# A change to a kernel

A Trainium2 kernel in Tile for eight cores. Each change is traced through the code before it is run; then its result is given, and at the end why.

## The inputs

From the reference program:

~~~python
D_MODEL = 1024
BATCH = 1
SEQ = 1024
DEPTH = 1
HEAD_DIM = 64
MIX_WIDTH = D_MODEL
A_HEADS = (MIX_WIDTH // 2) // HEAD_DIM
A_KV_HEADS = 2
A_GROUP = A_HEADS // A_KV_HEADS
B_HEADS = (MIX_WIDTH // 2) // HEAD_DIM
WINDOW = 128
BLOCK = 128
D_FF = 4 * D_MODEL
EPS = 1e-6
A_Q_W = A_HEADS * HEAD_DIM
A_KV_W = A_KV_HEADS * HEAD_DIM
B_W = B_HEADS * HEAD_DIM
IN_SPLITS = tuple(np.cumsum([A_Q_W, A_KV_W, A_KV_W, B_W, B_W, B_W]).tolist())
IN_WIDTH = A_Q_W + 2 * A_KV_W + 3 * B_W + B_HEADS
kernel_name = "hybrid_swa_sinks_fox_sqrelu"
_drawn_inputs = setup_float32
def setup_float32(seed: int = 0) -> dict:
    key = jax.random.key(0)
    ks = jax.random.split(key, 14)
    f32 = jnp.float32
    x = jax.random.normal(ks[0], (BATCH, SEQ, D_MODEL), f32)
    attn_norm_g = 1.0 + 0.02 * jax.random.normal(ks[1], (D_MODEL,), f32)
    w_in = jax.random.normal(ks[2], (D_MODEL, IN_WIDTH), f32) * D_MODEL ** -0.5
    b_forget = 2.0 + 0.5 * jax.random.normal(ks[3], (B_HEADS,), f32)
    q_norm_a = 1.0 + 0.02 * jax.random.normal(ks[4], (HEAD_DIM,), f32)
    k_norm_a = 1.0 + 0.02 * jax.random.normal(ks[5], (HEAD_DIM,), f32)
    sink_logits = 0.5 * jax.random.normal(ks[6], (A_HEADS,), f32)
    q_norm_b = 1.0 + 0.02 * jax.random.normal(ks[7], (HEAD_DIM,), f32)
    k_norm_b = 1.0 + 0.02 * jax.random.normal(ks[8], (HEAD_DIM,), f32)
    w_out = jax.random.normal(ks[9], (MIX_WIDTH, D_MODEL), f32) * MIX_WIDTH ** -0.5
    mlp_norm_g = 1.0 + 0.02 * jax.random.normal(ks[10], (D_MODEL,), f32)
    w_up = jax.random.normal(ks[11], (D_MODEL, D_FF), f32) * D_MODEL ** -0.5
    w_down = jax.random.normal(ks[12], (D_FF, D_MODEL), f32) * D_FF ** -0.5
    return {"x": x, "attn_norm_g": attn_norm_g, "w_in": w_in, "b_forget": b_forget,
            "q_norm_a": q_norm_a, "k_norm_a": k_norm_a, "sink_logits": sink_logits,
            "q_norm_b": q_norm_b, "k_norm_b": k_norm_b, "w_out": w_out,
            "mlp_norm_g": mlp_norm_g, "w_up": w_up, "w_down": w_down}
def setup_float32(seed=0):
    import zlib
    import numpy as np
    out = dict(_drawn_inputs(seed))
    spreads = {}
    factors = {'attn_norm_g': 4.898,
     'q_norm_a': 8.0,
     'k_norm_a': 8.0,
     'q_norm_b': 8.0,
     'k_norm_b': 8.0,
     'mlp_norm_g': 8.97,
     'sink_logits': 8.0}
    for name, (base, spread) in spreads.items():
        noise = np.random.default_rng([zlib.crc32(name.encode()), seed]).standard_normal(out[name].shape)
        drawn = base * np.exp(spread * noise) if base else spread * noise
        out[name] = __import__('jax').numpy.asarray(drawn.astype(out[name].dtype))
    for name, factor in factors.items():
        out[name] = (out[name] * factor).astype(out[name].dtype)
    return out
def setup_inputs():
    return {k: jnp.asarray(v).astype(jnp.bfloat16) for k, v in setup_float32(0).items()}
~~~

## The kernel

This version passes the check below. Lines that stand in the diff are not repeated here, as marked.

~~~python
import ml_dtypes
import numpy as np
import concourse.bass as bass
import concourse.tile as tile
from concourse import mybir
from concourse.kernels.custom_comms.operand import DstId, get_peer_info, remote_transfer
from concourse.libnrt import PhysicalAddress, logical_to_physical_core_id
F32 = mybir.dt.float32
BF = mybir.dt.bfloat16
FP = mybir.dt.float16
ALU = mybir.AluOpType
ACT = mybir.ActivationFunctionType
AX = mybir.AxisListType
P = 128
NB = 8
GROUPS = [list(range(8))]
NEG = -1.0e30
EPS = 1e-6
MANUAL = {mybir.EngineType.PE, mybir.EngineType.Activation, mybir.EngineType.DVE}
def input_shard_spec():
    return {}
def core_on_chip(arm, r):
    lg = arm.logical - arm.logical % 8 + r
    return PhysicalAddress.from_phys(logical_to_physical_core_id(lg, arm.node_id_4), node_id=arm.node_id_4)
def split_mask(mask):
    bits = [1 << b for b in range(16) if mask >> b & 1]
    n = len(bits) // 8
    return [sum(bits[g * n : (g + 1) * n]) for g in range(8)]
def tables():
    q = np.arange(P)[:, None]
    k = np.arange(P)[None, :]
    ident = np.eye(P, dtype=np.float32)
    causal = np.where(k <= q, 0.0, NEG).astype(np.float32)
    tri = (q <= k).astype(np.float32)
    ones = np.ones((P, P), np.float32)
    cst = np.concatenate([ident, causal, causal.T, tri, ones], 1)
    ab = np.zeros((8, P, 4 * P), np.float32)
    for h in range(8):
        s = 2.0 ** -(h + 1)
        diag = np.where(k <= q, -s * (q - k), NEG)
        prev = np.where(k > q, -s * (q + P - k), NEG)
        ab[h] = np.concatenate([prev, diag, prev.T, diag.T], 1)
    return cst.astype(ml_dtypes.bfloat16), ab.astype(ml_dtypes.bfloat16)
def kernel(tc, ins, outs):
# ... lines 45 to 50 stand in the diff
    x = ins["x"][0]
    w_in = ins["w_in"].rearrange("(c p) e -> p c e", p=P)
    w_out = ins["w_out"]
    w_up = ins["w_up"].rearrange("(c p) e -> p c e", p=P)
    w_down = ins["w_down"].rearrange("(c p) e -> p c e", p=P)
    out = outs[0][0]
    nc.scalar.preload_act_table_set("natural_log_exp_and_others")
    from contextlib import ExitStack
    with ExitStack() as st:
        cp = st.enter_context(tc.sbuf_pool(name="const", bufs=1))
        wp = st.enter_context(tc.sbuf_pool(name="wts", bufs=1))
        sp = st.enter_context(tc.sbuf_pool(name="work", bufs=2))
        ps = st.enter_context(tc.psum_pool(name="ps", bufs=1))
        xlo = wp.tile([P, 4, 1024], BF, name="xlo", tag="xlo")
        xhi = wp.tile([P, 4, 1024], BF, name="xhi", tag="wd1_2")
        xb = [(xlo if i < 4 else xhi)[:, i % 4, :] for i in range(NB)]
        cst = cp.tile([P, 5 * P], BF, name="cst")
# ... lines 68 to 77 stand in the diff
            for g in range(3):
# ... lines 79 to 97 stand in the diff
        sb = cp.tile([P, 2], BF, name="sb")
        for o, n in enumerate(("sink_logits", "b_forget")):
# ... lines 100 to 105 stand in the diff
        xown = cp.tile([P, 1024], BF, name="xown")
        nc.sync.dma_start(
            out=xown[:],
            in_=x.rearrange("(i r a) d -> r i a d", i=8, r=8)[bass.ds(pid_s, 1)].rearrange("o i a d -> (o i) a d"),
        )
        wo = wp.tile([P, 8, 1024], BF, name="wo")
        for j in range(4):
            for z in range(2):
                nc.sync.dma_start(
                    out=wo[64 * z : 64 * z + 64, 2 * j : 2 * j + 2, :],
                    in_=w_out[z * 512 + j * 128 : z * 512 + (j + 1) * 128, :].rearrange("(r p) e -> p r e", p=64),
                )
        wu = [wp.tile([P, 8, 512], BF, name=f"wu{j}", tag=f"wu{j}") for j in range(8)]
        for j in range(8):
            for c in range(0, 8, 2):
                nc.sync.dma_start(
                    out=wu[j][:, c : c + 2, :], in_=w_up[:, c : c + 2, j * 512 : (j + 1) * 512]
                )
        wd = [[wp.tile([P, 8, 512], BF, name=f"wd{h}_{j}", tag=f"wd{h}_{j}") for j in range(4)] for h in range(2)]
        for h in range(2):
            for j in range(4):
                for c in range(0, 8, 2):
                    nc.sync.dma_start(
                        out=wd[h][j][:, c : c + 2, :],
                        in_=w_down[:, j * 8 + c : j * 8 + c + 2, h * 512 : (h + 1) * 512],
                    )
        man = tc.manual_schedule(engines=MANUAL)
        st.enter_context(man)
        epsb = cp.tile([P, 1], F32, name="epsb")
# ... lines 135 to 145 stand in the diff
        idf = cp.tile([P, P], FP, name="idf")
        nc.vector.tensor_copy(idf[:], idb)
        g1f = cp.tile([P, 8], F32, name="g1f")
        nc.vector.tensor_copy(g1f[:], g1[:])
        win = cp.tile([P, 8, 385], FP, name="win", tag="win")
        def scale_win(cs):
            for c in cs:
                if c % 2 == 0:
                    nc.vector.tensor_scalar(
                        out=win[:, c, :], in0=wraw[:, c, 0:385], scalar1=g1f[:, c : c + 1], scalar2=None, op0=ALU.mult
                    )
                else:
                    nc.scalar.activation(
                        out=win[:, c, :], in_=wraw[:, c, 0:385], func=ACT.Copy, scale=g1f[:, c : c + 1]
                    )
        cmask = cst[:, P : 3 * P]
        tro = cp.tile([P, 2 * P], FP, name="tro")
        nc.gpsimd.tensor_copy(tro[:], cst[:, 3 * P : 5 * P])
        tri = tro[:, 0:P]
        ones = tro[:, P : 2 * P]
        sbf = cp.tile([P, 2], F32, name="sbf")
        nc.gpsimd.tensor_copy(sbf[:], sb[:])
        g2f = cp.tile([P, 8], F32, name="g2f")
        nc.gpsimd.tensor_copy(g2f[:], g2[:])
        tsrc = [cp.tile([P, 4, P], FP, name=f"tsrc{i}") for i in range(3)]
        maug = [cp.tile([P, 2, P], FP, name=f"maug{i}") for i in range(2)]
        es = [cp.tile([P, 2], F32, name=f"es{i}") for i in range(2)]
# ... lines 173 to 178 stand in the diff
        spsum = cp.tile([P, 1], F32, name="spsum")
        nc.gpsimd.memset(spsum[:], 0.0)
        recv = [cp.tile([64, 8, P], BF, name=f"recv{h}") for h in range(2)]
        S = {}
        R = {}
        def Tmm(i):
            S[i] = dict(tp=ps.tile([P, 8, P], BF, name="tp", tag="tp"))
            for c in range(8):
# ... lines 187 to 206 stand in the diff
        def J2(i):
            xT, sqx, pj = S[i]["xT"], S[i]["sqx"], S[i]["pj"]
# ... lines 209 to 259 stand in the diff
            nc.vector.scalar_tensor_tensor(
                out=spl[:], in0=b["z"][:], scalar=0.0, in1=b["a"][:], op0=ALU.min, op1=ALU.subtract
            )
            b["hl"] = hl = sp.tile([P, 4], FP, name="hl", bufs=3)
            nc.vector.tensor_copy(hl[:, 0:1], spl[:])
            nc.vector.tensor_tensor(out=hl[:, 1:2], in0=spl[:], in1=hl[:, 0:1], op=ALU.subtract)
            if i > 0:
                nc.gpsimd.tensor_copy(hl[:, 2:3], spsum[:])
                nc.gpsimd.tensor_tensor(out=hl[:, 3:4], in0=spsum[:], in1=hl[:, 2:3], op=ALU.subtract)
            nc.gpsimd.tensor_tensor(out=spsum[:], in0=spsum[:], in1=spl[:], op=ALU.add)
        def C(i):
            hl = S[i]["hl"]
            c1 = R["acc"][:, 130:131]
            nc.tensor.matmul(c1, tri, hl[:, 0:1], start=True, stop=False)
            nc.tensor.matmul(c1, tri, hl[:, 1:2], start=False, stop=(i == 0))
# ... lines 275 to 280 stand in the diff
            )
            nc.vector.scalar_tensor_tensor(
# ... lines 283 to 298 stand in the diff
            return [blks[a : a + 4] for a in range(0, len(blks), 4)], lo
        def S1(i, between=None):
            t0 = slice(i * P, (i + 1) * P)
            chs, lo = chunks(i)
# ... lines 303 to 322 stand in the diff
                        e = nA + len(bl)
                        nc.tensor.matmul(
                            s[:, (e - 1) * P : e * P], idb, cmask[:, 0:P], start=False, stop=True
                        )
                if nA:
                    nc.vector.reduce_max(mx[:, 3:4], s[:, 0 : nA * P], axis=AX.X)
                if bl:
                    nc.vector.reduce_max(mx[:, ci : ci + 1], s[:, nA * P : (nA + len(bl)) * P], axis=AX.X)
                    mb.append(ci)
                if ci == 0 and between:
                    between()
            mg = maug[i % 2]
            if len(mb) > 1:
                nc.vector.reduce_max(mx[:, mb[0] : mb[0] + 1], mx[:, mb[0] : mb[-1] + 1], axis=AX.X)
            nc.vector.tensor_scalar(
                out=mg[:, 1, 64:65], in0=mx[:, 3:4], scalar1=sbf[:, 0:1], scalar2=-1.0 / 64, op0=ALU.max, op1=ALU.mult
            )
            nc.vector.tensor_scalar(
                out=mg[:, 0, 64:65], in0=mx[:, mb[0] : mb[0] + 1], scalar1=-1.0 / 64, scalar2=None, op0=ALU.mult
            )
            S[i]["mg"] = mg
        def ES(i):
            nc.scalar.activation(
# ... lines 346 to 364 stand in the diff
                        nc.tensor.matmul(
# ... lines 366 to 376 stand in the diff
                S[i]["s2"].append((s, ch))
        def EX(i, ci):
# ... lines 379 to 385 stand in the diff
        def PV(i):
            lo = 0 if i > 0 else 1
            pt = S[i]["p"]
            acc = R["acc"][:, 0:130].rearrange("p (g d) -> p g d", g=2)
            for s in range(lo, 2):
                nc.tensor.matmul(acc[:, 0, :], pt["A", s], vab[:, i - 1 + s, 1, :], start=(s == lo), stop=(s == 1))
            for j in range(i + 1):
                nc.tensor.matmul(acc[:, 1, :], pt["B", j], vab[:, j, 0, :], start=(j == 0), stop=(j == i))
            return acc
        def PN(i, acc):
            den = sp.tile([P, 2], F32, name="den")
            nc.vector.tensor_tensor(out=den[:], in0=acc[:, :, 64], in1=es[i % 2][:], op=ALU.add)
            nc.vector.reciprocal(den[:], den[:])
            mix = sp.tile([P, 2, 64], BF, name="mix")
            nc.vector.tensor_tensor(
                out=mix[:], in0=acc[:, :, 0:64], in1=den[:].unsqueeze(2).broadcast_to([P, 2, 64]), op=ALU.mult
            )
            del S[i]
            return mix
        def OPT(h):
            rT = ps.tile([P, 8, 64], BF, name="rT", tag="tp")
            for r in range(8):
                nc.tensor.transpose(rT[:, r, :], recv[h][:, r, :], idb[0:64, 0:64])
            mT = sp.tile([P, 8, 64], BF, name=f"mT{h}", tag="mT")
            nc.vector.tensor_copy(mT[:], rT[:])
            R["mT", h] = mT
        def OP(h, parts, tag, bufs):
            mT = R["mT", h]
            hs = slice(h * 64, h * 64 + 64)
            n = 8 // parts
            for z in range(parts):
                po = ps.tile([P, n, 64], F32, name="po", tag=tag, bufs=bufs)
                cs = slice(z * n, z * n + n)
                for c in range(n):
                    w = slice((z * n + c) * P, (z * n + c + 1) * P)
                    nc.tensor.matmul(po[:, c, :], xown[:, w], idb[:, hs], start=True, stop=False)
                    for r in range(8):
                        nc.tensor.matmul(po[:, c, :], wo[:, r, w], mT[:, r, :], start=False, stop=(r == 7))
                nc.vector.tensor_tensor(
                    out=R["hT"][:, h, cs, :], in0=po[:], in1=g2f[:, cs].unsqueeze(2).broadcast_to([P, n, 64]),
                    op=ALU.mult,
                )
# ... lines 428 to 434 stand in the diff
                        pu[:, f, :], wu[j][:, c, f * P : (f + 1) * P], R["hT"][:, h, c, :],
                        start=(c == 0), stop=(c == 7),
                    )
            rl = sp.tile([P, 4, 64], F32, name="rl", tag="rl", bufs=2)
            nc.scalar.activation(out=rl[:], in_=pu[:], func=ACT.Relu)
            nc.vector.scalar_tensor_tensor(
                out=R["hid"][:, j, :, h * 64 : h * 64 + 64], in0=pu[:], scalar=0.0, in1=rl[:],
                op0=ALU.max, op1=ALU.mult,
# ... lines 443 to 449 stand in the diff
            ssp = ps.tile([P, 512], F32, name="ssp", tag="acc")
            for c in range(8):
                nc.tensor.matmul(ssp[:, 0:1], R["sqT"][:, c, :], onesb[:], start=(c == 0), stop=(c == 7))
            r2 = sp.tile([P, 1], F32, name="r2")
            nc.vector.tensor_scalar(
                out=r2[:], in0=ssp[:, 0:1], scalar1=1.0 / 1024, scalar2=EPS, op0=ALU.mult, op1=ALU.add
            )
            nc.vector.reciprocal(r2[:], r2[:])
            R["r2"] = r2
        def send(i, acc):
            mix = PN(i, acc)
            h = i // 4
            incs[h] += cc.remote_dma_broadcast_einops(
                recv[h][16 * (i % 4) : 16 * (i % 4) + 16, :, :],
                mix[:].rearrange("p g d -> p (g d)"),
                remote_sem=cc.sems[h],
                rearrange="R (S a) f -> S a R f",
# ... lines 467 to 473 stand in the diff
            with tc.collective(replica_groups=GROUPS, shared_outs=[recv[0][:], recv[1][:]], sems=2) as cc:
                incs = [0, 0]
                Tmm(0)
                Tev(0)
# ... lines 478 to 492 stand in the diff
                        R["un"] += 1
# ... lines 494 to 527 stand in the diff
                        R["x1T"] = mid[:, 1, :].rearrange("p (c t) -> p c t", c=8)
                        R["sqT"] = mid[:, 2, :].rearrange("p (c t) -> p c t", c=8)
# ... lines 530 to 541 stand in the diff
                        S2(s - 3)
                        for ci in range(3):
                            EX(s - 3, ci)
# ... lines 545 to 556 stand in the diff
                        X1()
            tail = R["tail"]
            every = [wp.tile([P, 2, 8, 256], BF, name=f"every{h}", tag=f"wu{h}") for h in range(2)]
            for e in every:
# ... lines 561 to 567 stand in the diff
                            R["hid"][:, fb // 4, fb % 4, :],
                            wd[q // 2][fb // 8][:, fb % 8, (q % 2) * 256 : (q % 2) * 256 + 256],
                            start=(fb == 0), stop=(fb == 31),
                        )
                    yq = tail[:, 1, q * 256 : (q + 1) * 256]
                    nc.vector.scalar_tensor_tensor(
                        out=yq, in0=pd[:, 0:256], scalar=R["r2"][:], in1=tail[:, 0, q * 256 : (q + 1) * 256],
                        op0=ALU.mult, op1=ALU.add,
                    )
                    ev = every[q // 2][:, q % 2]
                    for arm in tc.SwitchCoreId([mybir.EngineType.Pool]):
                        rank = arm.logical % 8
                        base = core_on_chip(arm, 0)
                        peer = get_peer_info(arm.pa, base)
                        masks = split_mask(peer.peer_dma_mask)
                        c2.remote_dma_fused([
                            remote_transfer(
                                dst_ids=[DstId(rid=peer.peer_routing_id, pnc=peer.peer_pid)],
                                dma_engine_mask=masks[i],
                                remote_sem=c2.sems[q].sem,
                                src=yq[16 * i : 16 * i + 16, :],
                                dst=ev[16 * rank : 16 * rank + 16, i, :],
                            )
                            for i in range(8)
                        ])
                        if rank == 0:
                            n = 0
                            for r in range(8):
                                n += bin(get_peer_info(core_on_chip(arm, r), base).peer_dma_mask).count("1")
                            c2.wait_inc(c2.sems[q], n, acquire=[ev])
        ov = out.rearrange("(i p) d -> p i d", i=8)
        for q in range(4):
            nc.sync.dma_start(out=ov[:, :, q * 256 : (q + 1) * 256], in_=every[q // 2][:, q % 2])
~~~

## The check

Each version is built for the chip and then run in the instruction-level simulator with its race detector on. The run must end, and the outputs must be finite and agree with the reference within bounds. A version can fail by a data race, a semaphore race, a deadlock, NaN or inf, wrong values, a read of memory that it has not written, or a refusal by the build. The simulator fills memory that was never written with NaN and refuses most reads of bytes that still belong to an earlier tile. Tile gives a tile its slot at its first write; tiles of one tag take their slots in the order in which the code first writes them, while other ready work may be reordered; a deadlock over slots is found when the kernel is built. The race detector takes semaphore waits and drains, with what follows from them, as order. Queue order serves between TensorE's matmuls and transposes, except in the row-tile case below; on another engine it does not order a compute instruction's write after an earlier compute instruction's read, whatever the distance. It also counts as data races, when nothing orders them, two engines on one PSUM bank and 32-partition quadrant, reads included; two matmuls from different row tiles of one tiling mode into one bank and quadrant; and two Pool instructions in which different Q7 cores both read or both write the same 16 partitions, the cores being counted from each operand's start partition. A wait on an engine's compute instruction covers its earlier compute instructions. Most reads of SBUF or PSUM bytes last written under another tensor's name are refused, padding included.

## Change 1, to the kernel above

~~~diff
--- before.py
+++ after.py
@@ -45,6 +45,7 @@
     nc = tc.nc
     pid_s = nc.sync.partition_id()
     pid_g = nc.gpsimd.partition_id()
+    pid_a = nc.scalar.partition_id()
     cst_np, ab_np = tables()
     cst_d = nc.inline_tensor(cst_np, name="cst_tab")
     ab_d = nc.inline_tensor(ab_np, name="ab_tab")
@@ -68,10 +69,9 @@
         wraw = wp.tile([P, 8, 512], BF, name="wraw", tag="wd1_3")
         g1 = cp.tile([P, 8], BF, name="g1")
         nc.sync.dma_start(out=xb[0], in_=x[0:P, :])
-        nc.sync.dma_start(out=cst[:, 0:P], in_=cst_d[:, 0:P])
-        nc.sync.dma_start(out=g1[:], in_=ins["attn_norm_g"].rearrange("(c p) -> p c", p=P))
-        w_b = ins["w_in"][:, 768:2304].rearrange("(c p) (g h e) -> p c g h e", p=P, g=3, h=8)
-        w_kva = ins["w_in"][:, 512:768].rearrange("(c p) (g h e) -> p c g h e", p=P, g=2, h=2)
+        nc.scalar.dma_start(out=cst[:, 0:P], in_=cst_d[:, 0:P])
+        nc.scalar.dma_start(out=g1[:], in_=ins["attn_norm_g"].rearrange("(c p) -> p c", p=P))
+        nc.gpsimd.dma_start(out=wraw[:, :, 384:385], in_=w_in[:, :, bass.ds(2304 + pid_g, 1)])
         wslot = wraw[:, :, 0:384].rearrange("p c (g u e) -> p c g u e", g=3, u=2)
         for c0 in (0, 4):
             cs = slice(c0, c0 + 4)
@@ -79,19 +79,16 @@
                 nc.sync.dma_start(
                     out=wslot[:, cs, g, 0, :], in_=w_in[:, cs, bass.ds(768 + 512 * g + pid_s * 64, 64)]
                 )
+            nc.scalar.dma_start(out=wslot[:, cs, 0, 1, :], in_=w_in[:, cs, bass.ds(pid_a * 64, 64)])
             for g in range(2):
-                nc.sync.dma_start(
-                    out=wslot[:, cs, 1 + g, 1, :], in_=w_in[:, cs, bass.ds(512 + 128 * g + (pid_s // 4) * 64, 64)]
+                nc.scalar.dma_start(
+                    out=wslot[:, cs, 1 + g, 1, :], in_=w_in[:, cs, bass.ds(512 + 128 * g + (pid_a // 4) * 64, 64)]
                 )
-            nc.sync.dma_start(out=wslot[:, cs, 0, 1, :], in_=w_in[:, cs, bass.ds(pid_s * 64, 64)])
             if c0 == 0:
                 nc.sync.dma_start(out=xb[1], in_=x[P : 2 * P, :])
-                nc.sync.dma_start(out=wraw[:, :, 384:385], in_=w_in[:, :, bass.ds(2304 + pid_s, 1)])
         for i in range(2, NB):
             nc.sync.dma_start(out=xb[i], in_=x[i * P : (i + 1) * P, :])
-        gq = cp.tile([64, 4], BF, name="gq")
-        for o, n in enumerate(("q_norm_b", "q_norm_a", "k_norm_b", "k_norm_a")):
-            nc.gpsimd.dma_start(out=gq[:, o : o + 1], in_=ins[n].rearrange("(p o) -> p o", o=1))
+        gq = cp.tile([P, 4, 64], BF, name="gq")
         nc.gpsimd.dma_start(out=cst[:, P:], in_=cst_d[:, P:])
         abm = cp.tile([P, 4 * P], BF, name="abm")
         nc.gpsimd.dma_start(out=abm[:], in_=ab_d[bass.ds(pid_g, 1), :, :].rearrange("o p f -> (o p) f"))
@@ -100,6 +97,10 @@
             nc.gpsimd.dma_start(
                 out=sb[:, o : o + 1],
                 in_=ins[n][bass.ds(pid_g, 1)].rearrange("(o f) -> o f", o=1).broadcast_to([P, 1]),
+            )
+        for o, n in enumerate(("q_norm_b", "q_norm_a", "k_norm_b", "k_norm_a")):
+            nc.gpsimd.dma_start(
+                out=gq[:, o, :], in_=ins[n].rearrange("(o f) -> o f", o=1).broadcast_to([P, 64])
             )
         g2 = cp.tile([P, 8], BF, name="g2")
         nc.gpsimd.dma_start(out=g2[:], in_=ins["mlp_norm_g"].rearrange("(c p) -> p c", p=P))
@@ -135,11 +136,7 @@
         nc.vector.memset(epsb[:], EPS)
         onesb = cp.tile([P, 1], BF, name="onesb")
         nc.vector.memset(onesb[:], 1.0)
-        kT = cp.tile([P, 2, 1024], FP, name="kT")
-        qT = cp.tile([P, 2, 1024], FP, name="qT")
-        nc.vector.memset(qT[64:67, 0, :], 64.0)
-        nc.vector.memset(qT[64:67, 1, :], 0.0)
-        nc.vector.memset(qT[64:65, 0, :], 0.0)
+        qkT = cp.tile([P, 4, 1024], FP, name="qkT")
         vab = cp.tile([P, NB, 2, 65], BF, name="vab")
         nc.vector.memset(vab[:, :, :, 64:65], 1.0)
         idb = cst[:, 0:P]
@@ -173,6 +170,7 @@
         for i in range(3):
             nc.gpsimd.memset(tsrc[i][:], 0.0)
             nc.gpsimd.memset(tsrc[i][:, 2:4, 64:65], 64.0)
+            nc.gpsimd.memset(tsrc[i][:, 0:1, 65:67], 64.0)
         for i in range(2):
             nc.gpsimd.memset(maug[i][:], 0.0)
             nc.gpsimd.memset(es[i][:], 0.0)
@@ -187,20 +185,16 @@
                 nc.tensor.transpose(S[i]["tp"][:, c, :], xb[i][:, c * P : (c + 1) * P], idb)
         def Tev(i):
             tp = S[i]["tp"]
-            xa = sp.tile([P, 4, P], BF, name="xa", bufs=3)
-            xc = sp.tile([P, 4, P], BF, name="xc", bufs=3)
-            nc.vector.tensor_copy(xa[:], tp[:, 0:4, :])
-            nc.scalar.copy(xc[:], tp[:, 4:8, :])
-            sqa = sp.tile([P, 4, P], BF, name="sqa", bufs=3)
-            sqc = sp.tile([P, 4, P], BF, name="sqc", bufs=3)
-            nc.gpsimd.tensor_tensor(out=sqa[:], in0=xa[:], in1=xa[:], op=ALU.mult)
-            nc.gpsimd.tensor_tensor(out=sqc[:], in0=xc[:], in1=xc[:], op=ALU.mult)
-            S[i].update(
-                xT=[(xa if c < 4 else xc)[:, c % 4, :] for c in range(8)],
-                sqx=[(sqa if c < 4 else sqc)[:, c % 4, :] for c in range(8)],
-            )
+            xT = sp.tile([P, 8, P], BF, name="xT", bufs=2)
+            if i < 2:
+                nc.vector.tensor_copy(xT[:], tp[:])
+            else:
+                nc.scalar.copy(xT[:], tp[:])
+            sqx = sp.tile([P, 8, P], BF, name="sqx", bufs=2)
+            nc.gpsimd.tensor_tensor(out=sqx[:], in0=xT[:], in1=xT[:], op=ALU.mult)
+            S[i].update(xT=[xT[:, c, :] for c in range(8)], sqx=[sqx[:, c, :] for c in range(8)])
         def J1(i):
-            pj = ps.tile([P, 512], F32, name="pj", tag="pj", bufs=2)
+            pj = ps.tile([P, 512], F32, name="pj", tag="pj")
             S[i]["pj"] = pj
             for c in range(6):
                 nc.tensor.matmul(pj[:, 0:385], S[i]["xT"][c], win[:, c, :], start=(c == 0), stop=False)
@@ -209,51 +203,53 @@
             for c in range(6, 8):
                 nc.tensor.matmul(pj[:, 0:385], xT[c], win[:, c, :], start=False, stop=(c == 7))
             for c in range(8):
-                nc.tensor.matmul(pj[:, 400:401], sqx[c], onesb[:], start=(c == 0), stop=(c == 7))
+                nc.tensor.matmul(pj[:, 385:386], sqx[c], onesb[:], start=(c == 0), stop=(c == 7))
         def N1(i):
             b = S[i]
-            pj = b["pj"]
+            b["pjs"] = pj = sp.tile([P, 386], F32, name="pjs")
+            nc.scalar.copy(pj[:], b["pj"][:, 0:386])
             b["r"] = r = sp.tile([P, 1], F32, name="r")
-            nc.scalar.activation(out=r[:], in_=pj[:, 400:401], func=ACT.Ln, scale=1.0 / 1024, bias=epsb[:])
+            nc.scalar.activation(out=r[:], in_=pj[:, 385:386], func=ACT.Ln, scale=1.0 / 1024, bias=epsb[:])
+            b["sq"] = sq = sp.tile([P, 256], F32, name="sq", bufs=1)
+            nc.scalar.activation(out=sq[:], in_=pj[:, 0:256], func=ACT.Square)
+            nc.scalar.activation(out=r[:], in_=r[:], func=ACT.Exp, scale=-0.5)
+            b["pg"] = pg = sp.tile([P, 256], F32, name="pg", bufs=1)
+            nc.gpsimd.tensor_tensor(out=pg[:], in0=pj[:, 0:256], in1=gain[:], op=ALU.mult)
+            nc.gpsimd.tensor_scalar(
+                out=vab[:, i, :, 0:64], in0=pj[:, 256:384].rearrange("p (g d) -> p g d", g=2),
+                scalar1=r[:], scalar2=None, op0=ALU.mult,
+            )
+        def N2(i):
+            b = S[i]
+            pj = b["pjs"]
             b["v"] = v = sp.tile([P, 1], F32, name="v")
             nc.vector.tensor_scalar(
-                out=v[:], in0=pj[:, 400:401], scalar1=64 * EPS / 1024, scalar2=64 * EPS * EPS,
+                out=v[:], in0=pj[:, 385:386], scalar1=64 * EPS / 1024, scalar2=64 * EPS * EPS,
                 op0=ALU.mult, op1=ALU.add,
             )
-            b["sq"] = sq = sp.tile([P, 256], F32, name="sq")
-            nc.scalar.activation(out=sq[:], in_=pj[:, 0:256], func=ACT.Square)
-            nc.scalar.activation(out=r[:], in_=r[:], func=ACT.Exp, scale=-0.5)
-        def N2(i):
-            b = S[i]
             b["rs"] = rs = sp.tile([P, 4], F32, name="rs")
             nc.vector.tensor_reduce(
                 out=rs[:], in_=b["sq"][:].rearrange("p (g d) -> p g d", g=4), axis=AX.X, op=ALU.add
             )
             b["z"] = z = sp.tile([P, 1], F32, name="z")
             nc.vector.tensor_scalar(
-                out=z[:], in0=b["pj"][:, 384:385], scalar1=b["r"][:], scalar2=sbf[:, 1:2], op0=ALU.mult, op1=ALU.add
+                out=z[:], in0=pj[:, 384:385], scalar1=b["r"][:], scalar2=sbf[:, 1:2], op0=ALU.mult, op1=ALU.add
             )
         def N3(i):
             b = S[i]
             rs = b["rs"]
             nc.scalar.activation(out=rs[:], in_=rs[:], func=ACT.Ln, bias=b["v"][:])
+            b["a"] = a = sp.tile([P, 1], F32, name="a")
+            nc.scalar.activation(out=a[:], in_=b["z"][:], func=ACT.Abs)
             nc.scalar.activation(out=rs[:], in_=rs[:], func=ACT.Exp, scale=-0.5)
+            nc.scalar.activation(out=a[:], in_=a[:], func=ACT.Exp, scale=-1.0)
+            nc.scalar.activation(out=a[:], in_=a[:], func=ACT.Ln, bias=1.0)
             nc.vector.tensor_tensor(
                 out=tsrc[i % 3][:, :, 0:64],
-                in0=b["pj"][:, 0:256].rearrange("p (g d) -> p g d", g=4),
+                in0=b["pg"][:].rearrange("p (g d) -> p g d", g=4),
                 in1=rs[:].unsqueeze(2).broadcast_to([P, 4, 64]),
                 op=ALU.mult,
             )
-        def N4(i):
-            b = S[i]
-            b["a"] = a = sp.tile([P, 1], F32, name="a")
-            nc.scalar.activation(out=a[:], in_=b["z"][:], func=ACT.Abs)
-            nc.scalar.activation(out=a[:], in_=a[:], func=ACT.Exp, scale=-1.0)
-            nc.scalar.activation(
-                out=vab[:, i, :, 0:64], in_=b["pj"][:, 256:384].rearrange("p (g d) -> p g d", g=2),
-                func=ACT.Copy, scale=b["r"][:],
-            )
-            nc.scalar.activation(out=a[:], in_=a[:], func=ACT.Ln, bias=1.0)
         def N5(i):
             b = S[i]
             spl = sp.tile([P, 1], F32, name="spl")
@@ -275,6 +271,8 @@
             if i > 0:
                 nc.tensor.matmul(c1, ones, hl[:, 2:3], start=False, stop=False)
                 nc.tensor.matmul(c1, ones, hl[:, 3:4], start=False, stop=True)
+        def CE(i):
+            c1 = R["acc"][:, 130:131]
             ts = tsrc[i % 3]
             nc.vector.tensor_scalar(
                 out=ts[:, 2, 65:66], in0=c1, scalar1=-1.0 / 64, scalar2=None, op0=ALU.mult
@@ -283,16 +281,12 @@
                 out=ts[:, 2, 66:67], in0=c1, scalar=-1.0 / 64, in1=ts[:, 2, 65:66], op0=ALU.mult, op1=ALU.subtract
             )
         def Q(i):
-            t0 = slice(i * P, (i + 1) * P)
             ts = tsrc[i % 3]
-            tq = R["tqm"]
+            R["tq"] = tq = ps.tile([P, 4, P], FP, name="tq", tag="tq")
             for s in range(4):
                 nc.tensor.transpose(tq[:, s, :], ts[:, s, :], idf[:])
-            nc.vector.tensor_copy(kT[0:67, :, t0], tq[0:67, 2:4, :])
-            for s in range(2):
-                nc.scalar.activation(
-                    out=qT[0:64, s, t0], in_=tq[0:64, s, :], func=ACT.Copy, scale=R["gqf"][:, s : s + 1]
-                )
+        def QE(i):
+            nc.vector.tensor_copy(qkT[0:67, :, i * P : (i + 1) * P], R["tq"][0:67, :, :])
         def chunks(i):
             lo = 0 if i > 0 else 1
             blks = [("A", s) for s in range(lo, 2)] + [("B", j) for j in range(i + 1)]
@@ -303,20 +297,20 @@
             mx = sp.tile([P, 4], F32, name="mx")
             mb = []
             for ci, ch in enumerate(chs):
-                s = ps.tile([P, 512], F32, name="s", tag="s", bufs=3)
+                s = ps.tile([P, 512], F32, name="s", tag="s", bufs=4)
                 nA = sum(1 for t, _ in ch if t == "A")
                 bl = [j for t, j in ch if t == "B"]
                 if nA:
                     a0 = (i - 1 + lo) * P
                     nc.tensor.matmul(s[:, 0 : nA * P], idb, abm[:, lo * P : 2 * P], start=True, stop=False)
                     nc.tensor.matmul(
-                        s[:, 0 : nA * P], qT[0:67, 1, t0], kT[0:67, 1, a0 : (i + 1) * P], start=False, stop=True
+                        s[:, 0 : nA * P], qkT[0:67, 1, t0], qkT[0:67, 3, a0 : (i + 1) * P], start=False, stop=True
                     )
                 if bl:
                     b0, b1 = bl[0], bl[-1]
                     has_d = b1 == i
                     nc.tensor.matmul(
-                        s[:, nA * P : (nA + len(bl)) * P], qT[0:67, 0, t0], kT[0:67, 0, b0 * P : (b1 + 1) * P],
+                        s[:, nA * P : (nA + len(bl)) * P], qkT[0:67, 0, t0], qkT[0:67, 2, b0 * P : (b1 + 1) * P],
                         start=True, stop=not has_d,
                     )
                     if has_d:
@@ -346,19 +340,21 @@
                 out=es[i % 2][:, 0:1], in_=maug[i % 2][:, 1, 64:65], func=ACT.Exp, scale=64.0, bias=sbf[:, 0:1]
             )
         def M(i):
-            t0 = slice(i * P, (i + 1) * P)
             mg = maug[i % 2]
-            tm = R["tqm"][:, 4:6, :]
             for s in range(2):
-                nc.tensor.transpose(tm[:, s, :], mg[:, s, :], idf[:])
-            nc.vector.tensor_copy(qT[64:65, :, t0], tm[64:65, :, :])
+                nc.tensor.matmul(R["acc"][:, 256 + s * P : 384 + s * P], mg[:, s, :], idf[:], start=True, stop=True)
+        def ME(i):
+            nc.vector.tensor_copy(
+                qkT[64:65, 0:2, i * P : (i + 1) * P],
+                R["acc"][64:65, 256:512].rearrange("p (s t) -> p s t", s=2),
+            )
         def S2(i):
             t0 = slice(i * P, (i + 1) * P)
             chs, lo = chunks(i)
             S[i]["p"] = {}
             S[i]["s2"] = []
             for ci, ch in enumerate(chs):
-                s = ps.tile([P, 4, P], F32, name="s2", tag="s", bufs=3)
+                s = ps.tile([P, 4, P], F32, name="s2", tag="s", bufs=4)
                 for b, (t, j) in enumerate(ch):
                     if t == "A":
                         kb = i - 1 + j
@@ -366,11 +362,11 @@
                             s[:, b, :], idb, abm[:, (2 + j) * P : (3 + j) * P], start=True, stop=False
                         )
                         nc.tensor.matmul(
-                            s[:, b, :], kT[0:67, 1, kb * P : (kb + 1) * P], qT[0:67, 1, t0], start=False, stop=True
+                            s[:, b, :], qkT[0:67, 3, kb * P : (kb + 1) * P], qkT[0:67, 1, t0], start=False, stop=True
                         )
                     else:
                         nc.tensor.matmul(
-                            s[:, b, :], kT[0:67, 0, j * P : (j + 1) * P], qT[0:67, 0, t0], start=True, stop=(j < i)
+                            s[:, b, :], qkT[0:67, 2, j * P : (j + 1) * P], qkT[0:67, 0, t0], start=True, stop=(j < i)
                         )
                         if j == i:
                             nc.tensor.matmul(s[:, b, :], idb, cmask[:, P : 2 * P], start=False, stop=True)
@@ -379,7 +375,7 @@
             if i < 0 or ci >= len(S[i]["s2"]):
                 return
             s, ch = S[i]["s2"][ci]
-            p = sp.tile([P, 4, P], BF, name="p", bufs=6)
+            p = sp.tile([P, 4, P], BF, name="p", bufs=5)
             nc.scalar.activation(out=p[:, 0 : len(ch), :], in_=s[:, 0 : len(ch), :], func=ACT.Exp)
             for b, tj in enumerate(ch):
                 S[i]["p"][tj] = p[:, b, :]
@@ -428,7 +424,7 @@
                 nc.scalar.copy(R["x1T"][:, cs, hs], po[:])
                 nc.scalar.activation(out=R["sqT"][:, cs, hs], in_=po[:], func=ACT.Square)
         def U(h, j, tag):
-            pu = ps.tile([P, 4, 64], F32, name="pu", tag=tag, bufs=2 if tag == "pj" else 1)
+            pu = ps.tile([P, 4, 64], F32, name="pu", tag=tag)
             for f in range(4):
                 for c in range(8):
                     nc.tensor.matmul(
@@ -443,7 +439,7 @@
             )
         def X1():
             R["tail"] = tail = wp.tile([P, 8, 1024], BF, name="tail", tag="wo")
-            xt = ps.tile([P, 8, P], BF, name="xt", tag="tqm")
+            xt = ps.tile([P, 8, P], BF, name="xt", tag="tq")
             for c in range(8):
                 nc.tensor.transpose(xt[:, c, :], R["x1T"][:, c, :], idb)
             nc.vector.tensor_copy(tail[:, 0, :], xt[:].rearrange("p c d -> p (c d)"))
@@ -467,7 +463,7 @@
             )
             if i in (3, 7):
                 cc.wait_inc(cc.sems[h], incs[h], acquire=[recv[h][:]])
-        utags = ["pj", "pj"]
+        utags = ["pj", "tp"]
         def U0(j):
             U(0, j, utags[j % 2])
         if True:
@@ -478,15 +474,15 @@
                 scale_win(range(4))
                 Tmm(1)
                 Tev(1)
-                gqf = cp.tile([64, 2], F32, name="gqf")
+                gain = cp.tile([P, 256], F32, name="gain")
+                nc.gpsimd.memset(gain[:, 128:256], 1.0)
                 nc.vector.scalar_tensor_tensor(
-                    out=gqf[:], in0=gq[:, 0:2], scalar=8.0, in1=gq[:, 2:4], op0=ALU.mult, op1=ALU.mult
+                    out=gain[:, 0:128].rearrange("p (g d) -> p g d", g=2),
+                    in0=gq[:, 0:2, :], scalar=8.0, in1=gq[:, 2:4, :], op0=ALU.mult, op1=ALU.mult,
                 )
-                R["gqf"] = gqf
                 scale_win(range(4, 8))
                 def banks():
                     R["acc"] = ps.tile([P, 512], F32, name="acc", tag="acc")
-                    R["tqm"] = ps.tile([P, 6, P], FP, name="tqm", tag="tqm")
                 def fill(n):
                     for _ in range(n):
                         U0(R["un"])
@@ -494,34 +490,36 @@
                 R["un"] = 0
                 ok = lambda i: 0 <= i < NB
                 for s in range(12):
-                    if s < 11:
-                        banks()
+                    banks()
                     if ok(s):
                         J1(s)
+                        J2(s)
+                    if ok(s - 1):
+                        N3(s - 1)
+                        N5(s - 1)
+                    if ok(s - 3):
+                        ES(s - 3)
+                    if ok(s):
+                        N1(s)
+                    if s >= 9:
+                        fill(1)
                     if ok(s - 4):
                         acc = PV(s - 4)
-                    if ok(s - 1):
-                        N3(s - 1)
-                        N4(s - 1)
+                    if ok(s - 2):
+                        C(s - 2)
+                    if ok(s - 3):
+                        M(s - 3)
+                    if ok(s - 2):
+                        CE(s - 2)
+                    if ok(s - 3):
+                        ME(s - 3)
                     if ok(s - 4):
                         send(s - 4, acc)
                     if s == 11:
                         break
-                    if ok(s - 1):
-                        N5(s - 1)
-                    if ok(s - 3):
-                        ES(s - 3)
-                    if ok(s):
-                        J2(s)
-                        N1(s)
-                    if ok(s - 2):
-                        C(s - 2)
-                    if s >= 9:
-                        fill(1)
-                    if ok(s - 3):
-                        M(s - 3)
                     if s + 2 < NB:
                         Tmm(s + 2)
+                        Tev(s + 2)
                     if s == 7:
                         mid = cp.tile([P, 3, 1024], BF, name="mid", tag="win")
                         R["hT"] = mid[:, 0, :].rearrange("p (h c t) -> p h c t", h=2, c=8)
@@ -530,12 +528,12 @@
                         R["hid"] = wp.tile([P, 8, 4, P], BF, name="hid", tag="xlo")
                     if s == 8:
                         OPT(0)
+                    if ok(s - 2):
+                        Q(s - 2)
                     if ok(s):
                         N2(s)
-                    if s + 2 < NB:
-                        Tev(s + 2)
                     if ok(s - 2):
-                        Q(s - 2)
+                        QE(s - 2)
                     if s >= 9:
                         fill(1)
                     if ok(s - 3):
@@ -545,12 +543,12 @@
                     if s == 8:
                         OP(0, 1, "tp", 1)
                     if ok(s - 2):
-                        S1(s - 2)
+                        S1(s - 2, None)
                     if s >= 9:
                         fill(1)
                 fill(8 - R["un"])
                 OPT(1)
-                OP(1, 2, "s", 3)
+                OP(1, 2, "s", 4)
                 for j in range(8):
                     U(1, j, utags[j % 2])
                     if j == 2:
@@ -561,7 +559,7 @@
                 nc.gpsimd.memset(e[:], 0.0)
             with tc.collective(replica_groups=GROUPS, shared_outs=[e[:] for e in every], sems=4) as c2:
                 for q in range(4):
-                    pd = ps.tile([P, 512], F32, name="pd", tag="s", bufs=3)
+                    pd = ps.tile([P, 512], F32, name="pd", tag="s", bufs=4)
                     for fb in range(32):
                         nc.tensor.matmul(
                             pd[:, 0:256],
~~~

### Trace

1. Hunks in order.
 - `pid_a` is added on the Activation queue. `cst[:, 0:P]`, `g1` and the u=1 slots of `wraw` load from `nc.scalar`; column 384 loads from `nc.gpsimd`. `w_b` and `w_kva` go.
 - `gq` becomes [128,4,64], filled by four broadcast DMAs.
 - `kT`/`qT` become `qkT` [128,4,1024] fp16; the `qT` memsets go, and `tsrc` gets 64.0 at slot 0, columns 65:67.
 - `Tev` uses `xT`/`sqx`, bufs 2. `pj` has one bank, with the sum of squares at column 385.
 - `N1` copies `pj` to `pjs`, and Pool makes `pg` and `vab`. `N4` folds into `N3`/`N1`.
 - `C` splits off `CE`, `Q` splits off `QE`. `M` becomes a matmul into `acc` columns 256:512, with `ME` after it.
 - Tag `s` goes to 4 bufs, `p` to 5, `tqm` becomes `tq`, and `utags` becomes pj/tp. `gqf` becomes `gain`. The step loop is reordered.

2. PSUM count. Before: tp 1, pj 2, s 3, acc 1, tqm 1 = 8. After: tp 1, pj 1, s 4, acc 1, tq 1 = 8. Every printed `s` tile (S1, S2, OP(1), pd) now says 4. U on `tp` or `pj` takes the pool's 1. The largest tiles are 2 KiB, one bank each. It fits.

3. SBUF. Growth: gq about 480 B, gain 992, pjs 2×1568 with padding, pg 1024. Shrinkage: xa/xc/sqa/sqc 12288 to xT/sqx 8192, sq 1024, p 1024. The net is about −512 B, and qkT equals kT plus qT. Space is no worry.

4. Are all of `wraw` columns 0:385 loaded? For each c0, sync writes u=0 for g=0,1,2; scalar writes slots (0,1), (1,1), (2,1). Those are six 64-wide slots = 384 columns, and Pool adds 384 for all c. Sources 512+128g+64·(pid//4) are unchanged. `scale_win` reads through Tile's dependencies, so a different queue only changes the semaphore waited on.

5. Does the gain land on the right columns? `pj` holds qB, qA, kB, kA, vB, vA. `gain[:, 0:128]` is 8·gq[0:2]·gq[2:4], that is 8·q_b·k_b then 8·q_a·k_a; 128:256 is 1.0 from the Pool memset. `sq` is taken from the ungained `pj`, so `rs` keeps the old norm. Factors 8·8/8 = 8 agree. Values near 512 stay inside fp16. DVE and Pool write disjoint halves, both before `N1(0)`.

6. `qkT` rows: who writes 0:67 before `S1`? `QE` copies all four slots of `tq[0:67]`. Row 64 of the q slots is 0 from the tsrc memset, and of the k slots 64. Rows 65:67 of slot 0 are 64 (the new memset), of slot 1 zero. `CE` fills slot 2 columns 65 and 66; slot 3 is zero. That matches the removed memsets. `ME(i)` then puts the negative maximum in row 64 at step i+3, after `S1(i)` at i+2 and before `S2(i)`. No row is read unwritten.

7. Is `M` exact and legal? `mg` and `idf` are fp16 SBUF operands; the output is fp32 in PSUM. Only column 64 of `mg` is nonzero, so partition 64 gets each value times 1. `ME` reads acc[64:65, 256:512] as [1,2,128] and casts back to fp16 without loss.

8. Do several `start=True` groups in the `acc` bank damage one another? Middle trip s=5: PV(1) runs the A group to its stop, then the B group, then C(3) to column 130, then M(2) to 256:512. Per the Trainium skill's PSUM page, `first_mm` clears bits, not data. No group resumes after another's start, so CE, ME and PN read intact sums. In `pj`, columns 0:385 finish at J2's c=7 before column 385 starts.

9. Bank conflicts in `acc`: PE issues PV, C, M; DVE then runs CE, ME, PN. Could CE start while M still writes? Both touch one tile and one bank, and Tile serializes same-bank pairs of two engines within a tensor, so CE waits for M. The next step's PV writes a new `acc` tile, whose slot awaits PN's release. `pj` is read only by ACT's copy; later readers use `pjs` in SBUF, so the new Pool operands `pjs`, `gain`, `xT`, `r` are legal, and all start at partition 0.

10. Slots in code order, searching for a cycle.
 - xT/sqx: Tev(0), Tev(1) fill two; at s=0, J1(0) and J2(0) finish with slot 0 before Tev(2). At s=5, J2(5) precedes Tev(7).
 - pg, one buffer: pg(s−1) is read in N3(s−1), placed before N1(s). sq: N2(s) precedes N1(s+1).
 - pj: J1(s) follows the copy in N1(s−1).
 - p: PV(s−4) precedes EX(s−3); at most 3 for i=7 beside nothing older, against 5.
 - s: S2(7) takes three tiles before EX; four exist.
 - tp: the last Tmm is at s=5; OPT(0) and OP(0) at s=8 follow one another; fills begin at 9.
 In these tags, no later first write precedes the last reader it needs.

11. Last trip and fills. s=9 and s=10 give three fills each, s=11 one before the break: 7, then fill(1). U index ends at 7. At s=11 `banks()` supplies acc for PV(7); C and M are out of range. `hid` and `hT` are set at s=7, after J2(7) has read `win`, whose tag `mid` takes.

12. Small buffers: tsrc index i%3 is written in N3 at step i+1, read by Q at i+2. `es[i%2]`, written at i+3, is read by PN(i) at i+4 while ES(i+1) writes the other. hl from step i+1 serves C at i+2. vab column pairs are written at step i and first read by PV at i+4. Each read follows its writer by Tile's tracked dependency.

13. Moved waits: `send` still carries the `wait_inc` with unchanged counts for i=3 and 7. OPT(0) at s=8 follows send(3) at s=7; OPT(1) follows send(7). No peer needs a later action before its own send.

14. Forecast: nothing found fails. The riskiest new access is `ME`'s read of `acc` 256:512 in the bank that also holds PV's and C's sums; complete groups in PE order and the per-step `banks()` close it. The remaining doubt lies in unseen lines. A pass is expected.

Verdict before the run: it passes the check (chance of passing: 88 in 100).

### Result

The version passed the check.

## Why change 1 passed

A near version read memory that it had not written, or went out of bounds:

~~~text
concourse.bass_interp.WorkerFailure: Worker process crashed during simulation: 1 (exit code 1), 2 (exit code 1), 3 (exit code 1), 4 (exit code 1), 5 (exit code 1), 6 (exit code 1), 8 (exit code 1)
Worker 1 raised RuntimeError: Attempt to read data for psum tensor pj_330 (id: 3) accessed memory that's partially uninitialized
(The other workers' errors are in this exception's `raised`, and on stderr.)
~~~

From that version to this one:

~~~diff
--- before.py
+++ after.py
@@ -204,11 +204,11 @@
                 nc.tensor.matmul(pj[:, 0:385], xT[c], win[:, c, :], start=False, stop=(c == 7))
             for c in range(8):
-                nc.tensor.matmul(pj[:, 400:401], sqx[c], onesb[:], start=(c == 0), stop=(c == 7))
+                nc.tensor.matmul(pj[:, 385:386], sqx[c], onesb[:], start=(c == 0), stop=(c == 7))
         def N1(i):
             b = S[i]
-            b["pjs"] = pj = sp.tile([P, 401], F32, name="pjs")
-            nc.scalar.copy(pj[:], b["pj"][:, 0:401])
+            b["pjs"] = pj = sp.tile([P, 386], F32, name="pjs")
+            nc.scalar.copy(pj[:], b["pj"][:, 0:386])
             b["r"] = r = sp.tile([P, 1], F32, name="r")
-            nc.scalar.activation(out=r[:], in_=pj[:, 400:401], func=ACT.Ln, scale=1.0 / 1024, bias=epsb[:])
+            nc.scalar.activation(out=r[:], in_=pj[:, 385:386], func=ACT.Ln, scale=1.0 / 1024, bias=epsb[:])
             b["sq"] = sq = sp.tile([P, 256], F32, name="sq", bufs=1)
             nc.scalar.activation(out=sq[:], in_=pj[:, 0:256], func=ACT.Square)
@@ -225,5 +225,5 @@
             b["v"] = v = sp.tile([P, 1], F32, name="v")
             nc.vector.tensor_scalar(
-                out=v[:], in0=pj[:, 400:401], scalar1=64 * EPS / 1024, scalar2=64 * EPS * EPS,
+                out=v[:], in0=pj[:, 385:386], scalar1=64 * EPS / 1024, scalar2=64 * EPS * EPS,
                 op0=ALU.mult, op1=ALU.add,
             )
~~~

The decisive place is the new whole-range copy in `N1`. `nc.scalar.copy(pj[:], b["pj"][:, 0:386])` reads one contiguous run of PSUM, so every column of it must have been written. `J1` and `J2` write `pj[:, 0:385]`, and the sum of squares goes to `pj[:, 385:386]`, the very next column. Together they fill 0:386 with no gap.

The near version kept the sum at `pj[:, 400:401]` and copied `b["pj"][:, 0:401]`. Nothing printed writes columns 385 to 399, which are 15 columns. The simulator refused a read of "psum tensor pj_330" as "partially uninitialized". The message names the tensor but not the instruction; the copy in `N1` is the only printed read of that tensor, because the narrower reads that follow go to `pjs`.

The kernel before the change also put the sum at column 400, but had no such copy. It read 0:256, 256:384, 384:385 and 400:401 straight from `pj`, and each of those ranges was written. Separate reads protected it; packing the columns protects this version.

The deciding rule, that unwritten PSUM may as a rule not be read, comes from the stated check and the message. How the near version would behave on a chip was not run.

The trace in hindsight. The forecast was right. Step 8 decided most of it: columns 0:385 finish in `J2`, then column 385 is written. Step 9 identified the copy as the only reader of `pj`, but no step set its range 0:386 against the written columns, which is the point the near version fails on. Step 14 ranked `ME`'s read of `acc` as the riskiest access instead. The SBUF change of −512 B and the seven fills plus one recount correctly. The pass settles, for the simulator, step 14's doubt over unseen lines.

To carry over. When several narrow reads of a PSUM tile are replaced by one wide copy, compare the copied range column by column with what the matmuls write, and move outlying results next to the rest so that no gap is read.
